# A change to a kernel

A Trainium2 kernel in Tile. Each change is traced through the code before it is run; then its result is given, and at the end why.

## The inputs

From the reference program:

~~~python
D_MODEL = 1024
BATCH = 1
SEQ = 512
DEPTH = 1
A_HEADS = 8
A_DK = 128
A_DV = D_MODEL // A_HEADS
A_QK = A_HEADS * A_DK
A_V = A_HEADS * A_DV
B_HEADS = 4
B_DK = (D_MODEL // 2) // B_HEADS
B_DV = D_MODEL // B_HEADS
B_QK = B_HEADS * B_DK
B_V = B_HEADS * B_DV
GLA_RANK = 16
GLA_TAU = 16.0
CHUNK = 64
N_EXPERTS = 32
TOP_K = 4
D_FF = D_MODEL
SWIGLU_LIMIT = 7.0
SWIGLU_ALPHA = 1.702
MOE_BLOCK = 128
PLE_DIM = 256
LN_EPS = 1e-5
RMS_EPS = 1e-6
DN_ALPHA = (2.0 * DEPTH) ** 0.25
DN_BETA = (8.0 * DEPTH) ** -0.25
IN_SIZES = (A_QK, A_QK, A_V, A_V, B_QK, B_QK, B_V, B_V, GLA_RANK, D_MODEL, D_MODEL)
D_IN = sum(IN_SIZES)
kernel_name = 'hybrid_hgrn2_gla_moe_block'
_first_inputs = setup_inputs
_narrow_inputs = setup_inputs
~~~

The reference program's inputs, by name, type and shape:

~~~text
x: float32 [1, 512, 1024]
p: float32 [1, 1, 512, 256]
emb_ln_g: float32 [1024]
emb_ln_b: float32 [1024]
hgrn_lb: float32 [2, 1024]
w_in: float32 [1, 1024, 9232]
w_gla_up: float32 [1, 16, 512]
b_gla_up: float32 [1, 512]
norm_a_g: float32 [1, 128]
norm_b_g: float32 [1, 256]
w_proj_a: float32 [1, 1024, 1024]
w_proj_b: float32 [1, 1024, 1024]
w_out: float32 [1, 1024, 1024]
ln_mix_g: float32 [1, 1024]
ln_mix_b: float32 [1, 1024]
w_router: float32 [1, 1024, 32]
b_router: float32 [1, 32]
w_gate_up: float32 [1, 32, 1024, 2048]
b_gate_up: float32 [1, 32, 2048]
w_down: float32 [1, 32, 1024, 1024]
b_down: float32 [1, 32, 1024]
w_ple_gate: float32 [1, 1024, 1024]
w_ple_proj: float32 [1, 256, 1024]
ln_moe_g: float32 [1, 1024]
ln_moe_b: float32 [1, 1024]
~~~

## The kernel

This version passes the check below. Parts that the changes do not touch are left out, as marked.

~~~python
import math
from contextlib import ExitStack, nullcontext
import concourse.bass as bass
import concourse.tile as tile
from concourse import mybir
from concourse._compat import with_exitstack
from concourse.masks import make_identity
F32 = mybir.dt.float32
F32R = mybir.dt.float32r
BF16 = mybir.dt.bfloat16
I32 = mybir.dt.int32
U32 = mybir.dt.uint32
# ... lines 13 to 16 left out
PSUM = bass.MemoryType.PSUM
DRAM = bass.MemoryType.DRAM
P = 128
S = 512
NT = S // P
D = 1024
KD = D // P
NE = 32
TOPK = 4
DFF = 1024
LIMIT = 7.0
SW_ALPHA = 1.702
LN_EPS = 1e-5
# ... lines 30 to 32 left out
OFF_QA, OFF_FA, OFF_IA, OFF_GA = 0, 1024, 2048, 3072
OFF_QB, OFF_KB, OFF_VB, OFF_RB = 4096, 4608, 5120, 6144
# ... lines 35 to 43 stand in the diff
RING3 = 2
# ... lines 45 to 54 stand in the diff
FETCH_AT = 3
AFTER = 2
# ... lines 57 to 70 stand in the diff
    v_, s_, g_, t_ = nc.vector, nc.scalar, nc.gpsimd, nc.tensor
    def col(vec, n):
        return vec.rearrange("(n p) -> p n", p=P)
    def rowb(vec):
# ... lines 75 to 77 left out
    dram = ctx.enter_context(tc.tile_pool(name="dram", bufs=1, space=DRAM))
# ... lines 79 to 83 left out
    h2_d = dram.tile([S, D], F32, name="h2_d")
    y_d = dram.tile([S + P, D], F32, name="y_d")
    b_d = dram.tile([3 * NE, 3 * D], BF16, name="b_d")
    const = ctx.enter_context(tc.tile_pool(name="const", bufs=1, side="left"))
    split = ctx.enter_context(tc.tile_pool(name="split", bufs=3, side="left"))
    ring = ctx.enter_context(tc.tile_pool(name="ring", bufs=3, side="left"))
    vg_pool = ctx.enter_context(tc.tile_pool(name="vg", bufs=3, side="left"))
    hT = ctx.enter_context(tc.tile_pool(name="hT", bufs=4, side="left"))
    psm = ctx.enter_context(tc.tile_pool(name="psm", bufs=4, space=PSUM))
# ... lines 93 to 96 left out
    sp = start.enter_context(tc.tile_pool(name="start", bufs=2, side="right"))
# ... lines 98 to 100 left out
        xt = sp.tile([P, D], F32, name="xt", tag="xt", bufs=4)
# ... lines 102 to 110 left out
            raw = ring.tile([P, 4, 512], F32, name="raw", tag="raw")
# ... lines 112 to 116 left out
    ident = const.tile([P, P], F32, name="ident")
    make_identity(nc, ident)
    mhalf = const.tile([P, NT], F32, name="mhalf")
    v_.memset(mhalf, -0.5)
    ones_f = const.tile([P, P], F32, name="ones_f")
    v_.memset(ones_f, 1.0)
    def broadcast_row(dst, row):
        for i in range(2):
            pt = psm.tile([P, 512], F32, name="pbr", tag="att")
            t_.matmul(pt, ones_f[0:1, :], row[:, i * 512:(i + 1) * 512], start=True, stop=True)
            s_.activation(dst[:, i * 512:(i + 1) * 512], pt, AF.Copy)
    ahead = [SPLIT_AHEAD]
# ... lines 129 to 136 stand in the diff
        return hi, lo
    def mm3(items):
        for ps, (xh, xl), (wh, wl), start, stop, keep in items:
            for x, st in ((xl, start), (xh, False)):
                t_.matmul(ps, wh if keep else x, x if keep else wh, start=st, stop=False)
        for ps, (xh, xl), (wh, wl), start, stop, keep in items:
            t_.matmul(ps, wl if keep else xh, xh if keep else wl, start=False, stop=stop)
    def project(ps_pool, wap, ncols, act, mode, evac, raws=(), tiles=range(NT)):
        blocks = range(ncols // P) if mode == "T" else tiles
# ... lines 146 to 148 left out
        ps = [ps_pool.tile([P, 512], F32, name="proj", tag="proj", bufs=4) for _ in blocks]
# ... lines 150 to 153 left out
                raw = ring.tile([P, kper, ncols], F32, name="raw", tag="raw")
# ... lines 155 to 171 left out
    def row_stats(pool, src, m=P, keep=lambda ins: ins, bufs=1):
        st = pool.tile([m, 2, 6], F32, name="ln_st", tag="ln_st")
        for i in range(2):
            keep(v_.bn_stats(st[:, i, :], src[:, i * 512:(i + 1) * 512]))
        mv = pool.tile([m, 2], F32, name="ln_mv", tag="ln_mv", bufs=bufs)
        keep(v_.bn_aggr(mv, st))
        rs = pool.tile([m, 1], F32, name="ln_rs", tag="ln_rs", bufs=bufs)
        keep(v_.tensor_scalar(rs, mv[:, 1:2], LN_EPS, None, op0=ALU.add))
        g_.tensor_tensor(rs, rs, mhalf[:m, 0:1], op=ALU.pow)
        return mv[:, 0:1], rs
    def normed(dst, src, stats, gb, bb, keep=lambda ins: ins):
        mean, rs = stats
        keep(v_.scalar_tensor_tensor(dst, src, mean, gb, op0=ALU.subtract, op1=ALU.mult))
        keep(v_.scalar_tensor_tensor(dst, dst, rs, bb, op0=ALU.mult, op1=ALU.add))
    def layer_norm(pool, dst, src, gb, bb, m=P):
# ... lines 187 to 193 left out
        for half in range(2):
            pt = psm.tile([P, 4, P], F32, name="pt", tag="att")
# ... lines 196 to 207 left out
    att = ExitStack()
# ... lines 209 to 216 left out
    g_.affine_select(cmask_f, ones_f, pattern=[[1, P]], base=0, channel_multiplier=-1,
                     compare_op=ALU.is_ge, fill=0.0)
# ... lines 219 to 260 left out
        first, last = bs[:, :, 0], bs[:, :, sub - 1]
        r2 = ap_.tile([P, ns], F32, name="r2", tag="r2")
        v_.tensor_tensor(r2, first, last, op=ALU.add)
# ... lines 264 to 268 left out
        s_.activation(qt, en, AF.Exp, scale=gs)
        s_.activation(en, en, AF.Exp, scale=-gs)
        v_.tensor_tensor(qt, qt, q, op=ALU.mult)
        v_.scalar_tensor_tensor(en, k, kmul, en, op0=ALU.mult, op1=ALU.mult)
# ... lines 273 to 303 left out
        for lv, half in enumerate((0, 1, 2, 4, 8, 16, 32, 64)):
# ... lines 305 to 383 left out
                po = psm.tile([P, 512], F32, name="po", tag="att")
# ... lines 385 to 404 left out
                pt = psm.tile([P, 512], F32, name="pt", tag="att")
# ... lines 406 to 439 left out
        bs, ks, qs, vg = {}, {}, {}, {}
# ... lines 441 to 458 left out
        st = {}
# ... lines 460 to 499 left out
        v_.tensor_reduce(fm, flags, axis=AX.X, op=ALU.max)
        v_.tensor_scalar(fm, fm, 1.0, None, op0=ALU.is_gt)
# ... lines 502 to 506 left out
    def join_a(oT):
        for c in range(2):
            gate = (gate_b, gt)[c]
            nc.sync.dma_start(gate, ga_d[4 * c:4 * c + 4].rearrange("i p t -> p i t"))
            def ev(i, ps):
                v_.tensor_tensor(gate[:, i, :], ps, gate[:, i, :], op=ALU.mult)
                if i % 2:
                    g_.dma_start(m1_d[4 * c + i - 1:4 * c + i + 1].rearrange("i p t -> p i t"), gate[:, i - 1:i + 1, :])
            project(psm, a["w_proj_a"][0][:, c * 512:(c + 1) * 512], 512, lambda k: oT[k], "T", ev)
# ... lines 516 to 523 stand in the diff
        v_.tensor_tensor(lrl[:, :, :16], lrw, f32(lrh[:, :, :16]), op=ALU.subtract)
        pl = psm.tile([P, 512], F32, name="pl", tag="proj", bufs=4)
        for k in range(KD):
# ... lines 527 to 532 left out
        bs, ks, qs, vg = {}, {}, {}, {}
        for h in range(4):
            pg = psm.tile([P, 512], F32, name="pg", tag="att")
# ... lines 536 to 559 left out
        st = {}
# ... lines 561 to 610 left out
    last = part_a(None, oTa)
# ... lines 612 to 619 left out
        for u, dst in enumerate((vt, gt)):
# ... lines 621 to 623 left out
    with tc.If(wide[0] > 0):
        with tc.tile_pool(name="rob", bufs=1, side="right") as rp:
# ... lines 626 to 648 left out
    rtc = ctx.enter_context(tc.tile_pool(name="rtc", bufs=1, side="right"))
    ep = ctx.enter_context(tc.tile_pool(name="ep", bufs=1, side="right"))
    h2x = ExitStack()
    h2p = h2x.enter_context(tc.tile_pool(name="h2p", bufs=1, side="right"))
    K4 = NT * TOPK
    brt = rtc.tile([1, NE], F32, name="brt")
    wrw = h2p.tile([P, KD, NE], F32, name="wrw")
    iota_e = rtc.tile([P, NE], F32, name="iota_e")
    iota_s = rtc.tile([P, P], F32, name="iota_s")
    pcol = rtc.tile([P, 1], F32, name="pcol")
# ... lines 659 to 667 stand in the diff
    tixf = rtc.tile([P, NT, TOPK], F32, name="tixf")
    mask = rtc.tile([P, NT, NE], F32, name="mask")
    mask_b = rtc.tile([P, NT, NE], BF16, name="mask_b")
# ... lines 671 to 683 stand in the diff
        nc.gpsimd.dma_start(wrw, a["w_router"][0].rearrange("(k p) e -> p k e", p=P))
        nc.gpsimd.dma_start(brt, a["b_router"][0].rearrange("(o e) -> o e", o=1))
        g_.iota(iota_e, pattern=[[1, NE]], base=0, channel_multiplier=0, allow_small_or_imprecise_dtypes=True)
# ... lines 687 to 710 stand in the diff
            for n in range(NT):
                t_.matmul(pv[:, e, :], ohs[:, n, e, :], ids[:, n, :], start=(n == 0), stop=(n == NT - 1))
        tb = pool.tile([P, ne, 3], F32, name="tb", tag="tb")
# ... lines 714 to 729 stand in the diff
        v_.tensor_tensor(ws, ws, tw[:, :, 2], op=ALU.add)
    def tables(pool, e0, ne, base, gi, si, ws, places):
# ... lines 732 to 739 stand in the diff
    s_.activation(sig_cap, sig_cap, AF.Sigmoid, scale=SW_ALPHA)
    brows = ep.tile([P, 3 * D], BF16, name="brows")
    bhl, bdl = brows[:, :2 * DFF], brows[:, 2 * DFF:]
    sel = ep.tile([P, NE], BF16, name="sel")
# ... lines 744 to 750 left out
    gb2 = h2p.tile([P, 2, D], F32, name="gb2")
# ... lines 752 to 781 left out
    plp = plx.enter_context(tc.tile_pool(name="plp", bufs=1, side="left"))
# ... lines 783 to 797 stand in the diff
    ohs_f = ep.tile([P, K4 * NE + NT * M], F32, name="ohs_f", tag="xg")
    oh = ohs_f[:, :K4 * NE].rearrange("p (k e) -> p k e", e=NE)
    ohf = ohs_f[:, K4 * NE:].rearrange("p (n m) -> p n m", m=M)
# ... lines 801 to 804 left out
    ohs0 = rtc.tile([P, NT, 4, P], BF16, name="ohs", tag="ohs")
    lg = psm.tile([P, 4, P], F32, name="plg", tag="att")[:, :, :NE]
    ppv = psm.tile([P, 4, P], F32, name="ppos", tag="att")[:, :, :NE]
# ... lines 808 to 810 left out
        for half in range(2):
            pt = psm.tile([P, 4, P], F32, name="pt", tag="att")
# ... lines 813 to 841 left out
    def place(n, halves=(0, 1)):
# ... lines 843 to 850 left out
    def embed(i):
        n = i % NT
        cs = slice(i // NT * P, (i // NT + 1) * P)
        if n == 0:
            raw = emb["gate"] = plp.tile([P, KD, P], F32, name="rawg", tag="rawg")
            nc.scalar.dma_start(raw, a["w_ple_gate"][0][:, cs].rearrange("(k q) c -> q k c", q=P))
            rawp = emb["proj"] = plp.tile([P, 2, P], F32, name="rawp")
            nc.scalar.dma_start(rawp, a["w_ple_proj"][0][:, cs].rearrange("(k q) c -> q k c", q=P))
            emb["out"] = plp.tile([P, NT, P], F32, name="stg")
        t = slice(n * P, (n + 1) * P)
        pg = psm.tile([P, 512], F32, name="ple", tag="att")
        for k in range(KD):
            t_.matmul(pg[:, :P], H2[:, k, t], emb["gate"][:, k, :], start=(k == 0), stop=(k == KD - 1))
        for k in range(2):
            t_.matmul(pg[:, P:2 * P], pT[:, k, t], emb["proj"][:, k, :], start=(k == 0), stop=(k == 1))
        dst = emb["out"][:, n, :]
        s_.activation(dst, pg[:, :P], AF.Sigmoid)
        v_.tensor_tensor(dst, pg[:, P:2 * P], dst, op=ALU.mult)
        if n == NT - 1:
            nc.gpsimd.dma_start(y_d[:S, cs].rearrange("(n q) c -> q n c", q=P), emb["out"], accum_op=ALU.add)
# ... lines 871 to 873 left out
        items = []
# ... lines 875 to 882 left out
        return {n: psm.tile([P, 512], F32, name="proj", tag="proj", bufs=4) for n in tiles}
    def add_out(c, ps):
        cs = slice(c * 512, (c + 1) * 512)
# ... lines 886 to 888 left out
        held, ps = [], out_banks((0, 1))
# ... lines 890 to 894 left out
        pt = psm.tile([P, 512], F32, name="pt", tag="att")
# ... lines 896 to 901 left out
    ps = out_banks((2, 3))
# ... lines 903 to 908 left out
    ps = out_banks((2, 3))
# ... lines 910 to 915 left out
    for n in (2, 3):
# ... lines 917 to 930 stand in the diff
    place(0)
# ... lines 932 to 938 left out
    place(2, (0,))
    chosen = choose(3, 4)
    place(2, (1,))
    low_after += [chosen] * 3
# ... lines 943 to 949 stand in the diff
        t2 = tmp.rearrange("p (e f) -> p e f", f=NE)
        v_.tensor_tensor(t2, key[:, None, :].to_broadcast([P, NE, NE]), key[:, :, None].to_broadcast([P, NE, NE]),
                         op=ALU.is_gt)
        v_.tensor_reduce(rank, t2, axis=AX.X, op=ALU.add)
        one = tmp[:, :NE]
        v_.tensor_tensor(one, rank, sel, op=ALU.mult)
        mine = rtc.tile([P, 1], F32, name="mine")
        v_.tensor_reduce(mine, one, axis=AX.X, op=ALU.add)
        v_.tensor_scalar(sel_by, ranks_c, mine, None, op0=ALU.is_equal)
# ... lines 959 to 967 left out
        v_.tensor_reduce(chosen_place, t3, axis=AX.X, op=ALU.add)
        v_.tensor_tensor(t3, oh, rank[:, None, :].to_broadcast([P, K4, NE]), op=ALU.mult)
        v_.tensor_reduce(chosen_rank, t3, axis=AX.X, op=ALU.add)
# ... lines 971 to 983 left out
    def first_tables():
        pc = psm.tile([P, 512], F32, name="pcnt", tag="att")
# ... lines 986 to 991 left out
        v_.tensor_tensor(cap, pc[:, :NE], cap, op=ALU.subtract)
        cm = rtc.tile([1, 1], F32, name="cm")
# ... lines 994 to 1010 stand in the diff
        v_.tensor_reduce(sm, ex, axis=AX.X, op=ALU.add)
# ... lines 1012 to 1025 stand in the diff
            s_.activation(tmp, hr[:, n, :], AF.Copy, scale=ALPHA)
            nc.scalar.dma_start(y_d[n * P:(n + 1) * P, :], tmp)
        nc.scalar.dma_start(y_d[S:], hr[:, 0, :])
    def more_experts(pool, ps_pool, e, gi_d, si_d, ws_d):
# ... lines 1030 to 1035 left out
        xg = pool.tile([P, D], F32, name="xgo", tag="xgo")
        g_.indirect_dma_start(out=xg, out_offset=None, in_=h2_d,
                              in_offset=bass.IndirectOffsetOnAxis(ap=ge, axis=0))
        def turned(src):
            dst = pool.tile([P, KD, P], F32, name="turned", tag="turned")
            for half in range(2):
                pt = ps_pool.tile([P, 4, P], F32, name="pto", tag="att")
                for j in range(4):
                    k = half * 4 + j
                    t_.transpose(pt[:, j, :], src[:, k * P:(k + 1) * P], ident)
                v_.tensor_copy(dst[:, half * 4:half * 4 + 4, :], pt)
            return dst
        xT = turned(xg)
        pg = [ps_pool.tile([P, 512], F32, name=f"pgo{i}", tag="proj", bufs=4) for i in range(4)]
# ... lines 1050 to 1069 left out
        po = [ps_pool.tile([P, 512], F32, name=f"poo{i}", tag="att") for i in range(2)]
        for k in range(KD):
            raw = pool.tile([P, D], F32, name="wdo", bufs=2)
# ... lines 1073 to 1075 left out
        og = pool.tile([P, D], F32, name="ogo")
        bt = pool.tile([P, D], F32, name="bdo")
        nc.sync.dma_start(bt, a["b_down"][0][de, :].to_broadcast([P, D]))
        for j in range(2):
            c = slice(j * 512, (j + 1) * 512)
            v_.tensor_tensor(og[:, c], po[j], bt[:, c], op=ALU.add)
            s_.activation(og[:, c], og[:, c], AF.Copy, scale=we)
# ... lines 1083 to 1128 stand in the diff
    def fetch_rows():
        for n in range(NT):
            fetched = nc.sync.dma_start(yts[n], y_d[n * P:(n + 1) * P, :])
        return fetched
    keep = tc.keep_in_program_order
    side = []
    def take_step():
        if side:
            side.pop(0)()
    def norm_steps():
        got = {}
        def first(n):
            mean, rs = got[n] = row_stats(ep, yts[n], keep=keep, bufs=NT + 1)
            if n in POOL_ROWS:
                g_.tensor_tensor(mean, mean, rs, op=ALU.mult)
                g_.tensor_scalar(mean, mean, -1.0, None, op0=ALU.mult)
        def second(n):
            if n in POOL_ROWS:
                shift, rs = got[n]
                keep(s_.activation(yts[n], yts[n], AF.Identity, scale=rs, bias=shift))
                g_.tensor_tensor(yts[n], yts[n], gb3, op=ALU.mult)
                g_.tensor_tensor(yts[n], yts[n], bb3, op=ALU.add)
            else:
                normed(yts[n], yts[n], got[n], gb3, bb3, keep)
            nc.sync.dma_start(out[n * P:(n + 1) * P, :], yts[n])
        def wait():
            pass
# ... lines 1156 to 1183 stand in the diff
        else:
            wg_e, wd_e = a["w_gate_up"][0][e:e + 1], a["w_down"][0][e:e + 1]
            pick = sel[:, e:e + 1]
# ... lines 1187 to 1190 left out
        if e == NE - 1:
            yr = rows_to_add_to(e)
# ... lines 1193 to 1295 stand in the diff
    plx.close()
    most = nc.values_load(over[0:1, 0:1], min_val=0, max_val=S)
    gi_d = dram.tile([NE, P], I32, name="gi_d")
# ... lines 1299 to 1306 stand in the diff
                             tixf.rearrange("p n k -> p (n k)")[:, :, None].to_broadcast([P, K4, NE]), op=ALU.is_equal)
            weight_parts(ohn)
# ... lines 1309 to 1311 left out
        for blk in range((S - SHORT_CAP + P - 1) // P):
            base = blk * P
            with tc.If(most > base):
                with tc.tile_pool(name="ov", bufs=1, side="left") as op:
                    gi = op.tile([P, NE], I32, name="gio")
# ... lines 1317 to 1325 left out
        with tc.tile_pool(name="fin", bufs=1, side="left") as fp:
            gb3 = fp.tile([P, D], F32, name="gb3")
            bb3 = fp.tile([P, D], F32, name="bb3")
# ... lines 1329 to 1353 left out
~~~

## The check

Each version is built for the chip and then run in the instruction-level simulator with its race detector on. The run must end, and the outputs must be finite and agree with the reference within bounds. A version can fail by a data race, a semaphore race, a deadlock, NaN or inf, wrong values, a read of memory that it has not written, or a refusal by the build. The simulator fills memory that was never written with NaN and refuses most reads of bytes that still belong to an earlier tile. Tile gives a tile its slot at its first write; tiles of one tag take their slots in the order in which the code first writes them, while other ready work may be reordered; a deadlock over slots is found when the kernel is built.

## Change 1, to the kernel above

~~~diff
--- before.py
+++ after.py
@@ -35,9 +35,11 @@
 OFF_LR, OFF_GTA, OFF_GTB = 7168, 7184, 8208
 RANGE_32 = 80.0
 RANGE_SUB = 140.0
+BLOCKS = ((0, 64), (64, 32))
 CAP = 96
 SHORT_CAP = 64
-SHORT = 12
+SHORT_AT = range(7, 32, 2)
+SHORT = len(SHORT_AT)
 FIXED = 2
 SPLIT_AHEAD = 300
 ORDER = "0gb1w2w3"
@@ -45,10 +47,7 @@
 FREE = 3
 LATE = 4
 TURN_AT = 3
-HALF_AT = 1
 TABLES_AT = 3
-TAB = 2
-LAST = 1
 NORM_AT = 17
 STEPS = "0 142 5367"
 POOL_ROWS = (0, 1)
@@ -57,14 +56,14 @@
 def f32(ap):
     return ap.bitcast(F32)
 def order_of_ranks():
-    n = NE - FIXED - 1
-    short = [i * SHORT // n != (i + 1) * SHORT // n for i in range(n)]
-    longer, shorter = iter(range(FIXED, NE - 1 - SHORT)), iter(range(NE - 1 - SHORT, NE - 1))
-    ranks = list(range(FIXED)) + [next(shorter if b else longer) for b in short] + [NE - 1]
-    return ranks, [False] * FIXED + short + [False]
+    short = [e in SHORT_AT for e in range(NE)]
+    longer, shorter = iter(range(NE - SHORT)), iter(range(NE - SHORT, NE))
+    return [next(shorter if b else longer) for b in short], short
 RANKS, IS_SHORT = order_of_ranks()
-def slots(e):
-    return SHORT_CAP if IS_SHORT[e] else CAP
+def blocks(e):
+    return [(i, first, n, P // n) for i, (first, n) in enumerate(BLOCKS[:1] if IS_SHORT[e] else BLOCKS)]
+def by_parts(rows, n):
+    return rows.rearrange("s (j d) -> (s j) d", j=n)
 @with_exitstack
 def block_kernel(ctx: ExitStack, tc: tile.TileContext, a: dict, out: bass.AP):
     nc = tc.nc
@@ -129,8 +128,8 @@
     low_after = []
     def split_parts(src, shape, tag="w"):
         with tc.high_priority(offset=ahead[0]):
-            hi = split.tile(shape, F32R, name="hi_" + tag, tag="hi")
-            lo = split.tile(shape, F32R, name="lo_" + tag, tag="lo")
+            both = split.tile([P, 2] + shape[1:], F32R, name="parts_" + tag, tag="parts")
+            hi, lo = both[:, 0], both[:, 1]
             s_.activation(hi, src, AF.Copy)
             with tc.issue_after(low_after.pop()) if low_after else nullcontext():
                 v_.tensor_tensor(lo, src, f32(hi), op=ALU.subtract)
@@ -516,8 +515,8 @@
     def part_b(lmask, oT, lead):
         lrw = ap_.tile([P, KD, 16], F32, name="lrw", tag="lrw", bufs=1)
         nc.sync.dma_start(lrw, w_in[:, OFF_LR:OFF_LR + 16].rearrange("(k p) c -> p k c", p=P))
-        lrh = split.tile([P, KD, P], F32R, name="lrh", tag="hi")
-        lrl = split.tile([P, KD, P], F32R, name="lrl", tag="lo")
+        lrs = split.tile([P, 2, KD, P], F32R, name="lrs", tag="parts")
+        lrh, lrl = lrs[:, 0], lrs[:, 1]
         v_.memset(f32(lrh), 0.0)
         v_.memset(f32(lrl), 0.0)
         s_.activation(lrh[:, :, :16], lrw, AF.Copy)
@@ -659,9 +658,9 @@
     dump = rtc.tile([P, 1], F32, name="dump")
     ones_b = rtc.tile([P, P], BF16, name="ones_b")
     tri = rtc.tile([P, P], BF16, name="tri")
-    gidx = rtc.tile([P, NE], I32, name="gidx")
-    sidx = rtc.tile([P, NE], I32, name="sidx")
-    wslot = rtc.tile([P, NE], F32, name="wslot")
+    gidx = rtc.tile([P, NE, 2], I32, name="gidx")
+    sidx = rtc.tile([P, NE, 2], I32, name="sidx")
+    wslot = rtc.tile([P, NE, 2], F32, name="wslot")
     over = rtc.tile([1, 1], I32, name="over")
     top = rtc.tile([P, NT, 8], F32, name="top")
     tix = rtc.tile([P, NT, 8], U32, name="tix")
@@ -671,13 +670,15 @@
     pos1 = rtc.tile([P, NT, NE], F32, name="pos1")
     place1 = rtc.tile([P, NT, NE], F32, name="place1")
     ranks_c = rtc.tile([P, NE], F32, name="ranks_c")
+    slot_of = rtc.tile([P, 2, P], BF16, name="slot_of")
+    row_mul = rtc.tile([P, 4], F32, name="row_mul")
+    row_add = rtc.tile([P, 4], F32, name="row_add")
     key = rtc.tile([P, NE], F32, name="key")
     key_c = rtc.tile([P, NE], F32, name="key_c")
     rank = rtc.tile([P, NE], F32, name="rank")
     order = rtc.tile([1, NE], I32, name="order")
     ex = rtc.tile([P, NT, TOPK], F32, name="ex")
-    before = rtc.tile([P, NT, LAST], F32, name="before")
-    others = rtc.tile([P, NT, LAST], F32, name="others")
+    token1 = rtc.tile([P, NT], F32, name="token1")
     ids = rtc.tile([P, NT, 3], BF16, name="ids")
     wparts = rtc.tile([P, NT, NE, 3], BF16, name="wparts")
     def routing_setup():
@@ -687,24 +688,37 @@
         g_.iota(iota_s, pattern=[[1, P]], base=1, channel_multiplier=0, allow_small_or_imprecise_dtypes=True)
         g_.iota(pcol, pattern=[[0, 1]], base=0, channel_multiplier=1, allow_small_or_imprecise_dtypes=True)
         v_.tensor_scalar(dump, pcol, float(S), None, op0=ALU.add)
+        v_.memset(row_add, 0.0)
+        for i, first, n, parts in blocks(0):
+            for c in (i, i + 2):
+                v_.memset(row_mul[:, c:c + 1], float(parts))
+            for j in range(parts):
+                r = slice(j * n, j * n + n)
+                v_.tensor_copy(slot_of[:, i, r], iota_s[:, first:first + n])
+                for c in (i, i + 2):
+                    v_.memset(row_add[r, c:c + 1], float(j))
         for i, r in enumerate(RANKS):
             g_.memset(ranks_c[:, i:i + 1], float(r))
         v_.tensor_scalar(key_c, iota_e, -1.0, float(NE), op0=ALU.mult, op1=ALU.add)
         for i in range(FIXED):
             v_.memset(key_c[:, i:i + 1], float((FIXED + 1 - i) * 32 * (S + 1) * 2))
-        v_.memset(key_c[:, NE - 1:], -float(32 * (S + 1) * 2))
         v_.memset(ones_b, 1.0)
         v_.tensor_scalar(tri, iota_s, -1.0, pcol, op0=ALU.add, op1=ALU.is_gt)
         for n in range(NT):
             v_.memset(ids[:, n, 0:1], float(n * P))
-            v_.tensor_scalar(others[:, n, :], pcol.to_broadcast([P, LAST]), float(n * P + 1), None, op0=ALU.add)
+            v_.tensor_scalar(token1[:, n:n + 1], pcol, float(n * P + 1), None, op0=ALU.add)
             v_.tensor_copy(ids[:, n, 1:2], pcol)
         v_.memset(ids[:, :, 2:3], 1.0)
     def one_hot_slots(ohs, n, e0, ne, base, places):
         v_.scalar_tensor_tensor(
             ohs[:, n], places[:, n, e0:e0 + ne, None].to_broadcast([P, ne, P]), float(-base),
             iota_s[:, None, :].to_broadcast([P, ne, P]), op0=ALU.add, op1=ALU.is_equal)
-    def table_rows(pool, ohs, ne, gi, si):
+    def block_slots(ohs, e0):
+        for n in range(NT):
+            for j in range(2):
+                v_.tensor_tensor(ohs[:, n, 2 * j:2 * j + 2], place1[:, n, e0 + j:e0 + j + 1, None].to_broadcast([P, 2, P]),
+                                 slot_of, op=ALU.is_equal)
+    def table_rows(pool, ohs, ne, gi, si, parts):
         pt = psm.tile([P, 512], F32, name="ptab", tag="att")
         pv = pt[:, :ne * 3].rearrange("p (e c) -> p e c", c=3)
         for e in range(ne):
@@ -714,16 +728,20 @@
         v_.tensor_copy(tb.rearrange("p e c -> p (e c)"), pt[:, :ne * 3])
         ti = pool.tile([P, ne], F32, name="ti", tag="ti")
         v_.tensor_tensor(ti, tb[:, :, 0], tb[:, :, 1], op=ALU.add)
-        v_.tensor_copy(gi, ti)
         em = pool.tile([P, ne], F32, name="em", tag="em")
         v_.tensor_scalar(em, tb[:, :, 2], -1.0, 1.0, op0=ALU.mult, op1=ALU.add)
-        v_.scalar_tensor_tensor(si, em, dump, ti, op0=ALU.mult, op1=ALU.add)
-    def table_weights(pool, ohs, e0, ne, ws):
+        v_.scalar_tensor_tensor(em, em, dump, ti, op0=ALU.mult, op1=ALU.add)
+        for rows, dst in ((ti, gi), (em, si)):
+            if parts:
+                v_.tensor_tensor(rows, rows, row_mul, op=ALU.mult)
+                v_.tensor_tensor(rows, rows, row_add, op=ALU.add)
+            v_.tensor_copy(dst, rows)
+    def table_weights(pool, ohs, e0, ne, per, ws):
         pt = psm.tile([P, 512], F32, name="ptab", tag="att")
         pv = pt[:, :ne * 3].rearrange("p (e c) -> p e c", c=3)
         for e in range(ne):
             for n in range(NT):
-                t_.matmul(pv[:, e, :], ohs[:, n, e, :], wparts[:, n, e0 + e, :], start=(n == 0), stop=(n == NT - 1))
+                t_.matmul(pv[:, e, :], ohs[:, n, e, :], wparts[:, n, e0 + e // per, :], start=(n == 0), stop=(n == NT - 1))
         tw = pool.tile([P, ne, 3], F32, name="tw", tag="tw")
         v_.tensor_copy(tw.rearrange("p e c -> p (e c)"), pt[:, :ne * 3])
         v_.tensor_tensor(ws, tw[:, :, 0], tw[:, :, 1], op=ALU.add)
@@ -732,8 +750,10 @@
         ohs = pool.tile([P, NT, ne, P], BF16, name="ohs", tag="ohs")
         for n in range(NT):
             one_hot_slots(ohs, n, e0, ne, base, places)
-        table_rows(pool, ohs, ne, gi, si)
-        table_weights(pool, ohs, e0, ne, ws)
+        table_rows(pool, ohs, ne, gi, si, False)
+        table_weights(pool, ohs, e0, ne, 1, ws)
+    def pair(t, e0):
+        return t[:, e0:e0 + 2, :].rearrange("p e i -> p (e i)")
     M = CAP
     sig_cap = ep.tile([P, 1], F32, name="sig_cap")
     v_.memset(sig_cap, LIMIT)
@@ -783,15 +803,7 @@
     moe2 = ExitStack()
     ring3 = moe2.enter_context(tc.tile_pool(name="ring3", bufs=RING3, side="right"))
     shp = moe2.enter_context(tc.tile_pool(name="shp", bufs=1, side="right"))
-    picks = [shp.tile([P, 2, SHORT_CAP], BF16, name=f"pick{i}") for i in range(2)]
-    for t in picks:
-        v_.memset(t, 0.0)
-    shift = shp.tile([P, P], F32R, name="shift")
-    v_.memset(f32(shift), 0.0)
-    v_.tensor_copy(shift[SHORT_CAP:, :SHORT_CAP], ident[SHORT_CAP:, SHORT_CAP:])
-    lows = [shp.tile([P, 512], F32R, name=f"lows{i}") for i in range(2)]
-    for t in lows:
-        v_.memset(f32(t[:SHORT_CAP, :]), 0.0)
+    xs, as_ = [shp.tile([P, KD, CAP], F32, name=f"turned{i}") for i in range(2)]
     pT = plp.tile([P, 2, S], F32, name="pT")
     ptile = ep.tile([P, NT, 256], F32, name="ptile", tag="xg")
     nc.gpsimd.dma_start(ptile, a["p"][0, 0].rearrange("(n q) d -> q n d", q=P))
@@ -917,14 +929,10 @@
         for m in range(1, 4):
             out_sums({n: ps[n]}, m, held[m], False, m == 3)
         add_out(0, {n: ps[n]})
-    xt, at = [hT.tile([P, 2, KD, M], F32R, name=f"turned{i}", tag="A") for i in range(2)]
-    for t in (xt, at):
-        g_.tensor_copy(t[:, 0, 0, :1], ones_f[:, :1])
     px = [psm.tile([P, 4, P], F32, name="px", tag="proj", bufs=4) for _ in range(2)]
-    zeros_b = rtc.tile([1, 512], BF16, name="zeros_b")
-    v_.memset(zeros_b, 0.0)
     def frame(half, start):
-        t_.matmul(px[half].rearrange("p k m -> p (k m)"), ones_b[0:1, :], zeros_b, start=start, stop=not start)
+        nothing, one = sel[0:1, 1:2].to_broadcast([1, P]), ones_b[0:1, 0:1].to_broadcast([1, 512])
+        t_.matmul(px[half].rearrange("p k m -> p (k m)"), nothing, one, start=start, stop=not start)
     frame(0, True)
     frame(1, True)
     choose(0, 2)
@@ -943,7 +951,6 @@
     for half in range(2):
         place(3, (half,))
         frame(half, False)
-    v_.tensor_copy(before, ppv[:, :, NE - LAST:])
     def sort_experts(pc):
         tmp = ep.tile([P, D], F32, name="tmp", tag="og")
         v_.scalar_tensor_tensor(key, pc, 32.0, key_c, op0=ALU.mult, op1=ALU.add)
@@ -994,17 +1001,8 @@
         v_.tensor_reduce(cm, cap[0:1, :], axis=AX.X, op=ALU.max)
         v_.tensor_scalar(cm, cm, 0.0, None, op0=ALU.max)
         v_.tensor_copy(over, cm)
-        le = slice(NE - LAST, NE)
-        cnt = rtc.tile([P, LAST], F32, name="cnt")
-        v_.tensor_copy(cnt, pc[:, le])
-        v_.tensor_tensor(others, others, before, op=ALU.subtract)
-        v_.tensor_tensor(others, others, cnt[:, None, :].to_broadcast([P, NT, LAST]), op=ALU.add)
-        v_.tensor_tensor(before, mask[:, :, le], others, op=ALU.mult)
-        v_.tensor_tensor(others, others, before, op=ALU.subtract)
-        v_.tensor_tensor(place1[:, :, le], place1[:, :, le], others, op=ALU.add)
-        for n in range(NT):
-            one_hot_slots(ohs0, n, 0, 4, 0, place1)
-        table_rows(rtc, ohs0, 4, gidx[:, :4], sidx[:, :4])
+        block_slots(ohs0, 0)
+        table_rows(rtc, ohs0, 4, pair(gidx, 0), pair(sidx, 0), True)
         v_.tensor_tensor(ex, top[:, :, :TOPK], top[:, :, 0:1].to_broadcast([P, NT, TOPK]), op=ALU.subtract)
         s_.activation(ex, ex, AF.Exp)
         sm = rtc.tile([P, NT], F32, name="sm")
@@ -1012,14 +1010,35 @@
         v_.reciprocal(sm, sm)
         v_.tensor_tensor(ex, ex, sm[:, :, None].to_broadcast([P, NT, TOPK]), op=ALU.mult)
         weight_parts(oh)
-        table_weights(rtc, ohs0, 0, 4, wslot[:, :4])
+        table_weights(rtc, ohs0, 0, 4, 2, pair(wslot, 0))
     def caps(dst):
-        v_.tensor_scalar(dst, rank, float(NE - 1 - SHORT), float(SHORT_CAP - CAP), op0=ALU.is_ge, op1=ALU.mult)
+        v_.tensor_scalar(dst, rank, float(NE - SHORT), float(SHORT_CAP - CAP), op0=ALU.is_ge, op1=ALU.mult)
         v_.tensor_scalar(dst, dst, float(CAP), None, op0=ALU.add)
-        v_.memset(dst[:, NE - 1:], float(CAP))
     def main_tables(e0):
-        es = slice(e0, e0 + 4)
-        tables(rtc, e0, 4, 0, gidx[:, es], sidx[:, es], wslot[:, es], place1)
+        ohs = rtc.tile([P, NT, 4, P], BF16, name="ohs", tag="ohs")
+        block_slots(ohs, e0)
+        table_rows(rtc, ohs, 4, pair(gidx, e0), pair(sidx, e0), True)
+        table_weights(rtc, ohs, e0, 4, 2, pair(wslot, e0))
+    def fill_last():
+        mine = rtc.tile([P, NT], F32, name="mine_f", tag="tw")
+        mine_b = rtc.tile([P, NT], BF16, name="mine_b")
+        place = place1[:, :, NE - 1]
+        v_.tensor_scalar(mine, place, 0.0, None, op0=ALU.is_gt)
+        v_.tensor_copy(mine_b, mine)
+        pm = psm.tile([P, 512], F32, name="plast", tag="att")
+        for n in range(NT):
+            for i in range(n):
+                t_.matmul(pm[:, n:n + 1], ones_b, mine_b[:, i:i + 1], start=(i == 0), stop=False)
+            t_.matmul(pm[:, n:n + 1], tri, mine_b[:, n:n + 1], start=(n == 0), stop=True)
+        for n in range(NT):
+            t_.matmul(pm[:, NT:NT + 1], ones_b, mine_b[:, n:n + 1], start=(n == 0), stop=(n == NT - 1))
+        counts = rtc.tile([P, NT + 1], F32, name="counts", tag="tb")
+        v_.tensor_copy(counts, pm[:, :NT + 1])
+        v_.tensor_tensor(token1, token1, counts[:, :NT], op=ALU.subtract)
+        v_.tensor_scalar(token1, token1, counts[:, NT:], None, op0=ALU.add)
+        v_.tensor_scalar(mine, mine, -1.0, 1.0, op0=ALU.mult, op1=ALU.add)
+        v_.tensor_tensor(token1, token1, mine, op=ALU.mult)
+        v_.tensor_tensor(place, place, token1, op=ALU.add)
     def scaled_rows():
         for n in range(NT):
             tmp = ep.tile([P, D], F32, name="tmp", tag="og")
@@ -1083,46 +1102,38 @@
         g_.indirect_dma_start(out=y_d, out_offset=bass.IndirectOffsetOnAxis(ap=se, axis=0), in_=og,
                               in_offset=None, compute_op=ALU.add)
     units = [vg_pool] * 2 + [ring3] * RING3 + [vg_pool] + [ring] * 3
-    units += [hT] * 2 + [gb2.rearrange("p j d -> p (j d)")]
+    units += [split] * 3 + [hT] * 4 + [gb2.rearrange("p j d -> p (j d)")]
     units += [hr[:, 2 * i:2 * i + 2, :].rearrange("p j d -> p (j d)") for i in range(2)]
     ctr = [0]
     def unit(src):
         u = units[ctr[0] % len(units)]
         ctr[0] += 1
-        if u in (vg_pool, ring, ring3, hT):
-            raw = u.tile(list(src.shape), F32, name="raw", tag="A" if u is hT else "raw")
+        if u in (vg_pool, ring, ring3, hT, split):
+            raw = u.tile(list(src.shape), F32, name="raw", tag={hT: "A", split: "parts"}.get(u, "raw"))
         else:
             raw = u if len(src.shape) == 2 else u.rearrange("p (j d) -> p j d", j=src.shape[1])
         load = nc.sync.dma_start(raw, src)
         if FREE <= ctr[0] <= len(units):
             tc.keep_in_program_order(load)
         return raw
-    def halve(pt, th, tl, m, half):
-        ks = slice(half * 4, half * 4 + 4)
-        s_.activation(th[:, ks, :m], pt[:, :, :m], AF.Copy)
-        v_.tensor_tensor(tl[:, ks, :m], pt[:, :, :m], f32(th[:, ks, :m]), op=ALU.subtract)
-    def transposed(src, th, tl, m, half):
+    def gather(e):
+        xg = ep.tile([P, D // 2 + D // 4], F32, name="xg", tag="xg")
+        for i, first, n, parts in blocks(e):
+            g_.indirect_dma_start(out=columns_of(xg, i), out_offset=None, in_=by_parts(h2_d, parts),
+                                  in_offset=bass.IndirectOffsetOnAxis(ap=gidx[:, e, i:i + 1], axis=0))
+        return xg
+    def columns_of(t, i):
+        return t[:, :D // 2] if i == 0 else t[:, D // 2:]
+    def turned(src, dst, block, cs):
+        i, first, n, parts = block
         pt = psm.tile([P, 4, P], F32, name="ptr", tag="att")
-        for j in range(4):
-            t_.transpose(pt[:, j, :m], src[:, j * P:(j + 1) * P], ident[:m, :m])
-        halve(pt, th, tl, m, half)
-    def gather(e):
-        m = slots(e)
-        xg = ep.tile([m, D], F32, name="xg", tag="xg")
-        g_.indirect_dma_start(out=xg, out_offset=None, in_=h2_d,
-                              in_offset=bass.IndirectOffsetOnAxis(ap=gidx[:m, e:e + 1], axis=0))
-        return xg
-    def parts_of(t, e):
-        if not IS_SHORT[e]:
-            return t[:, 0], t[:, 1]
-        both = side_by_side(t)
-        return both[:, :, 0, :], both[:, :, 1, :]
-    def side_by_side(t):
-        flat = t.rearrange("p a k m -> p (a k m)")[:, :KD * 2 * SHORT_CAP]
-        return flat.rearrange("p (k a m) -> p k a m", k=KD, a=2)
+        for j, c in enumerate(cs):
+            t_.transpose(pt[:, j, :], columns_of(src, i)[:, c * P:(c + 1) * P], ident)
+        s_.activation(dst[:, :, first:first + n].rearrange("p (j c) t -> p c j t", j=parts)[:, cs[0]:cs[-1] + 1],
+                      pt[:, :len(cs), :].rearrange("p c (j t) -> p c j t", j=parts), AF.Copy)
     def turn_tokens(xg, e):
-        for half in range(2):
-            transposed(xg[:, half * 512:(half + 1) * 512], *parts_of(xt, e), slots(e), half)
+        for block in blocks(e):
+            turned(xg, xs, block, range(KD // block[3]))
     def spread(dst, vec):
         nc.sync.dma_start(bb3[0:1, :], vec.rearrange("(o d) -> o d", o=1))
         broadcast_row(dst, bb3[0:1, :])
@@ -1156,28 +1167,54 @@
         side.extend([wait] * NORM_AT)
         for c in STEPS:
             side.append(wait if c == " " else lambda c=c: (first if c < "4" else second)(int(c) % 4))
-    def rows_of(e):
-        return bass.IndirectOffsetOnAxis(ap=sidx[:M, e:e + 1], axis=0)
+    def rows_of(e, i):
+        return bass.IndirectOffsetOnAxis(ap=sidx[:, e, i:i + 1], axis=0)
     def rows_to_add_to(e):
-        yr = ep.tile([M, D], F32, name="yr", tag="xg")
-        g_.indirect_dma_start(out=yr, out_offset=None, in_=y_d, in_offset=rows_of(e))
+        yr = ep.tile([P, D // 2], F32, name="yr", tag="xg")
+        g_.indirect_dma_start(out=yr, out_offset=None, in_=by_parts(y_d, 2), in_offset=rows_of(e, 0))
         return yr
-    def last_rows(e, po, yr):
+    def half_rows(dst, src):
         for j in range(2):
-            c = slice(j * 512, (j + 1) * 512)
-            keep(v_.scalar_tensor_tensor(yr[:, c], po[j][:M, :], wslot[:M, e:e + 1], yr[:, c], op0=ALU.mult, op1=ALU.add))
-        stats = row_stats(ep, yr, M, keep, NT + 1)
+            r = slice(j * SHORT_CAP, (j + 1) * SHORT_CAP)
+            s_.activation(dst[r, :], src[r, j * 512:(j + 1) * 512], AF.Copy)
+    def last_rows(e, po, yr, gain2, bias2):
+        keep(v_.scalar_tensor_tensor(yr, po, wslot[:, e, 0:1], yr, op0=ALU.mult, op1=ALU.add))
+        st = ep.tile([P, 6], F32, name="last_st")
+        mv = ep.tile([P, 2], F32, name="last_mv")
+        keep(v_.bn_stats(st, yr))
+        keep(v_.bn_aggr(mv, st))
+        pb = psm.tile([P, 512], F32, name="pboth", tag="att")[:, :2]
+        t_.matmul(pb, mean_of_two, mv, start=True, stop=True)
+        mr = ep.tile([P, 2], F32, name="last_mr")
+        keep(v_.tensor_tensor(mv[:, 0:1], mv[:, 0:1], pb[:, 0:1], op=ALU.subtract))
+        keep(v_.tensor_tensor(mv[:, 0:1], mv[:, 0:1], mv[:, 0:1], op=ALU.mult))
+        keep(v_.scalar_tensor_tensor(mr[:, 1:2], mv[:, 0:1], LN_EPS, pb[:, 1:2], op0=ALU.add, op1=ALU.add))
+        keep(v_.tensor_copy(mr[:, 0:1], pb[:, 0:1]))
+        g_.tensor_tensor(mr[:, 1:2], mr[:, 1:2], mhalf[:, 0:1], op=ALU.pow)
         while side:
             take_step()
-        normed(yr, yr, stats, gb3[:M], bb3[:M], keep)
-        g_.indirect_dma_start(out=out, out_offset=rows_of(e), in_=yr, in_offset=None)
+        normed(yr, yr, (mr[:, 0:1], mr[:, 1:2]), gain2, bias2, keep)
+        g_.indirect_dma_start(out=by_parts(out, 2), out_offset=rows_of(e, 0), in_=yr, in_offset=None)
     yts = [H2[:, 2 * n:2 * n + 2, :].rearrange("p k t -> p (k t)") for n in range(NT)]
     gb3 = pT.rearrange("p k t -> p (k t)")
     bb3 = plp.tile([P, D], F32, name="bb3", tag="rawg")
     done = []
+    def embeds(e):
+        while len(done) < min(e + 1 + (e >= NE - 7) + (e >= NE - 5), NE):
+            embed(len(done))
+            done.append(e)
+    def products(block, ps, x, w, start=False, stop=False, cs=None, closed=False):
+        i, first, n, parts = block
+        for j in range(parts):
+            cols = w.rearrange("p m (j c) -> p m j c", j=parts)[:, :, j, :]
+            m, c = cols.shape[1:]
+            dst = ps[j * n:(j + 1) * n, :m * c].rearrange("p (m c) -> p m c", m=m)
+            if cs is not None:
+                dst, cols = dst[:, :, cs], cols[:, :, cs]
+            t_.matmul(dst, x, cols, start=start, stop=stop, skip_group_check=closed)
     def expert(e):
-        m, short = slots(e), IS_SHORT[e]
-        if RANKS[e] != e or FIXED <= e < NE - 1:
+        short = IS_SHORT[e]
+        if e >= FIXED:
             number = nc.values_load(order[0:1, e:e + 1], engines=[mybir.EngineType.SP], min_val=0, max_val=NE - 1)
             wg_e, wd_e = a["w_gate_up"][0][bass.ds(number, 1)], a["w_down"][0][bass.ds(number, 1)]
             pick = sel_by[:, e:e + 1]
@@ -1193,103 +1230,124 @@
             fetched = fetch_rows()
             norm_steps()
         xg = gather(e + 1) if 0 < e < NE - 1 else None
-        if short:
-            picked = picks[e % 2]
-            s_.activation(picked[:, 0, :], pick.to_broadcast([P, SHORT_CAP]), AF.Copy)
-            pick = picked.rearrange("p a m -> p (a m)")
-        else:
-            pick = pick.to_broadcast([P, m])
-        rows = P if short else m
-        def biases(ps, src):
-            for i, t in enumerate(ps):
-                t_.matmul(t[:rows, :], pick, src[:, i * 512:(i + 1) * 512], start=True, stop=False)
-        pg = [psm.tile([P, 512], F32, name="pg", tag="proj", bufs=4) for i in range(4)]
-        biases(pg, bhl)
-        sgs = rtc.tile([m, 2, 512], F32, name="sgs", tag="ohs")
-        def activate(j):
-            sg, up = sgs[:, j, :], ep.tile([m, 512], F32, name="up", tag="up")
-            s_.activation(sg, pg[j][:m, :], AF.Sigmoid, scale=SW_ALPHA)
-            v_.tensor_scalar(up, pg[2 + j][:m, :], LIMIT + 1.0, 1.0 - LIMIT, op0=ALU.min, op1=ALU.max)
-            v_.scalar_tensor_tensor(sg, sg, sig_cap[:m], up, op0=ALU.min, op1=ALU.mult)
-            v_.scalar_tensor_tensor(sg, pg[j][:m, :], LIMIT, sg, op0=ALU.min, op1=ALU.mult)
-        def halves(wh, wl, j):
-            return wh[:, j * 512:(j + 1) * 512], wl[:, j * 512:(j + 1) * 512]
-        def products(t, k, items, last):
-            if short:
-                both = side_by_side(t)[:, k].rearrange("p a m -> p (a m)")
-                for part in range(2):
-                    for ps, w in items:
-                        t_.matmul(ps, both, w[part], start=False, stop=last and part == 1)
-            else:
-                mm3([(ps[:m, :], (t[:, 0, k, :m], t[:, 1, k, :m]), w, False, last, False) for ps, w in items])
-        def join(ps):
-            if short:
-                for t, low in zip(ps, lows):
-                    s_.activation(low[SHORT_CAP:, :], t[SHORT_CAP:, :], AF.Copy)
-                    t_.matmul(t, shift, low, start=False, stop=True, skip_group_check=True)
+        first, *more = blocks(e)
+        bias_up = bhl.rearrange("p (m c) -> p m c", m=2)
+        bias_down = bdl.rearrange("p (m c) -> p m c", m=1)
+        def tokens(t, k, block):
+            return t[:, k, block[1]:block[1] + block[2]]
+        def up(k, raw, **how):
+            w = raw.rearrange("p (m c) -> p m c", m=2)
+            for i in range(2):
+                products(first, pg[i], tokens(xs, k, first), w[:, i:i + 1], **how)
+                take_step()
+        def up_more(k, raw, **how):
+            for block in more:
+                products(block, pq, tokens(xs, k, block), raw.rearrange("p (m c) -> p m c", m=2), **how)
+        pg = [psm.tile([P, 512], F32, name="pg", tag="proj", bufs=4) for i in range(2)]
+        for i in range(2):
+            products(first, pg[i], pick.to_broadcast([P, first[2]]), bias_up[:, i:i + 1], True)
+        for block in more:
+            pq = psm.tile([P, 512], F32, name="pq", tag="proj", bufs=4)
+            products(block, pq, pick.to_broadcast([P, block[2]]), bias_up, True)
+        sgs = rtc.tile([P, D // 2 + D // 4], F32, name="sgs", tag="ohs")
+        def activate(gate, up, dst, n):
+            tmp = ep.tile([P, n], F32, name="up", tag="up")
+            s_.activation(dst, gate, AF.Sigmoid, scale=SW_ALPHA)
+            v_.tensor_scalar(tmp, up, LIMIT + 1.0, 1.0 - LIMIT, op0=ALU.min, op1=ALU.max)
+            v_.scalar_tensor_tensor(dst, dst, sig_cap, tmp, op0=ALU.min, op1=ALU.mult)
+            v_.scalar_tensor_tensor(dst, gate, LIMIT, dst, op0=ALU.min, op1=ALU.mult)
         late = []
         for k in range(KD):
             if e == 0 and k == TABLES_AT:
                 first_tables()
                 xg = gather(1)
+                main_tables(2)
             raw = unit(rows_up(k))
+            late.append((k, raw))
             if k < KD - LATE:
-                for h in range(2):
-                    wh, wl = split_parts(raw[:, h * D:(h + 1) * D], [P, D])
-                    products(xt, k, [(pg[2 * h + j], halves(wh, wl, j)) for j in range(2)], False)
-                    take_step()
-            else:
-                late.append((k, raw))
-        for j in range(2):
+                up(k, raw)
+                if k % 2:
+                    for old in late:
+                        up_more(*old)
+                    late = []
+        if short:
+            for h in range(2):
+                cs = slice(h * 256, (h + 1) * 256)
+                for k, raw in late:
+                    up(k, raw, cs=cs, stop=k == KD - 1, closed=h == 1)
+                activate(pg[0][:, cs], pg[1][:, cs], sgs[:, cs], 256)
+            turned(sgs, as_, first, range(2))
+        else:
             for k, raw in late:
-                wh, wl = split_parts(raw.rearrange("p (h j c) -> p h j c", h=2, j=2)[:, :, j, :], [P, 2, 512])
-                products(xt, k, [(pg[2 * h + j], (wh[:, h, :], wl[:, h, :])) for h in range(2)], k == KD - 1)
-                take_step()
-            join([pg[j], pg[2 + j]])
-            activate(j)
-            if j == 0:
-                transposed(sgs[:, 0, :], *parts_of(at, e), m, 0)
+                up(k, raw, stop=k == KD - 1)
+            activate(pg[0], pg[1], sgs[:, :512], 512)
+            for k, raw in late:
+                up_more(k, raw, stop=k == KD - 1)
+            activate(pq[:, :256], pq[:, 256:], sgs[:, 512:], 256)
+            turned(sgs, as_, first, range(4))
         if e == NE - 2:
             spread(gb3, a["ln_moe_g"][0])
+            gain2 = plp.tile([P, NT, P], F32, name="stg").rearrange("p n c -> p (n c)")
+            last_gain.append(gain2)
+            half_rows(gain2, gb3)
         if e == NE - 1:
             spread(bb3, a["ln_moe_b"][0])
         while len(done) < min(e + 1 + (e >= NE - 7) + (e >= NE - 5), NE):
             embed(len(done))
             done.append(e)
-        po = [psm.tile([P, 512], F32, name="po", tag="att") for i in range(2)]
-        biases(po, bdl)
-        for u in range(4):
-            if e == NE - 1 and u >= FETCH_AT:
+        po = psm.tile([P, 512], F32, name="po", tag="att")
+        products(first, po, pick.to_broadcast([P, first[2]]), bias_down, True)
+        for block in more:
+            turned(sgs, as_, block, range(2))
+            pq = psm.tile([P, 512], F32, name="pq", tag="att")
+            products(block, pq, pick.to_broadcast([P, block[2]]), bias_down, True)
+        todo = []
+        for i, u in enumerate((0, 2, 1, 3) if short else range(4)):
+            if e == NE - 1 and i >= FETCH_AT:
                 with tc.issue_after(fetched.ins):
                     raw = unit(rows_down(u))
             else:
                 raw = unit(rows_down(u))
-            if u == HALF_AT:
-                transposed(sgs[:, 1, :], *parts_of(at, e), m, 1)
-            if u == TURN_AT and xg is not None:
+            if short and i == 1:
+                turned(sgs, as_, first, range(2, 4))
+            if i == TURN_AT and xg is not None:
                 turn_tokens(xg, e + 1)
             for h in range(2):
-                k = 2 * u + h
-                wh, wl = split_parts(raw[:, h, :], [P, D])
-                products(at, k, [(po[j], halves(wh, wl, j)) for j in range(2)], k == KD - 1)
+                products(first, po, tokens(as_, 2 * u + h, first), raw[:, h:h + 1, :], stop=i == 3 and h == 1)
                 take_step()
-        join(po)
-        og = ep.tile([m, D], F32, name="og", tag="og")
-        for j in range(2):
-            s_.activation(og[:, j * 512:(j + 1) * 512], po[j][:m, :], AF.Copy, scale=wslot[:m, e:e + 1])
+                todo.append((2 * u + h, raw[:, h:h + 1, :]))
+            if i % 2:
+                for block in more:
+                    for k, w in todo:
+                        products(block, pq, tokens(as_, k, block), w, stop=k == KD - 1)
+                todo = []
+        og = ep.tile([P, D // 2 + D // 4], F32, name="og", tag="og")
+        for i, _, n, parts in blocks(e):
+            s_.activation(columns_of(og, i), (po, pq)[i][:, :D // parts] if i else po, AF.Copy, scale=wslot[:, e, i:i + 1])
         if e == NE - 1:
+            bias2 = xs.rearrange("p k t -> p (k t)")[:, :D // 2]
+            half_rows(bias2, bb3)
             while len(side) > AFTER:
                 take_step()
-            last_rows(e, po, yr)
+            last_rows(e, po, yr, last_gain[0], bias2)
             return og
-        g_.indirect_dma_start(out=y_d, out_offset=bass.IndirectOffsetOnAxis(ap=sidx[:m, e:e + 1], axis=0),
-                              in_=og, in_offset=None, compute_op=ALU.add)
+        for i, _, n, parts in blocks(e):
+            g_.indirect_dma_start(out=by_parts(y_d, parts), out_offset=rows_of(e, i), in_=columns_of(og, i), in_offset=None,
+                                  compute_op=ALU.add)
+    last_gain = []
+    mean_of_two = shp.tile([P, P], F32, name="mean_of_two")
+    for j in range(2):
+        for i in range(2):
+            r, c = (slice(x * SHORT_CAP, (x + 1) * SHORT_CAP) for x in (j, i))
+            g_.tensor_scalar(mean_of_two[r, c], ident[r, r], 0.5, None, op0=ALU.mult)
     for half in range(2):
-        halve(px[half], xt[:, 0], xt[:, 1], M, half)
+        s_.activation(xs[:, half * 4:half * 4 + 4, :], px[half][:, :, :M], AF.Copy)
     scaled_rows()
     for e in range(NE):
-        if e % 4 == TAB and e + 4 - TAB < NE:
-            main_tables(e + 4 - TAB)
+        if e % 2 == 0 and 0 < e < NE - 2:
+            if e == NE - 4:
+                fill_last()
+            main_tables(e + 2)
         og = expert(e)
     moe2.close()
     h2x.close()
@@ -1299,8 +1357,8 @@
     si_d = dram.tile([NE, P], I32, name="si_d")
     ws_d = dram.tile([NE, P], F32, name="ws_d")
     with tc.If(most > 0):
-        g_.indirect_dma_start(out=y_d, out_offset=bass.IndirectOffsetOnAxis(ap=sidx[:M, NE - 1:NE], axis=0),
-                              in_=og, in_offset=None, compute_op=ALU.add)
+        g_.indirect_dma_start(out=by_parts(y_d, 2), out_offset=bass.IndirectOffsetOnAxis(ap=sidx[:, NE - 1, 0:1], axis=0),
+                              in_=og[:, :D // 2], in_offset=None, compute_op=ALU.add)
         with tc.tile_pool(name="ovc", bufs=1, side="left") as oc:
             ohn = oc.tile([P, K4, NE], F32, name="ohn")
             v_.tensor_tensor(ohn, iota_e[:, None, :].to_broadcast([P, K4, NE]),
~~~

### Trace

**Step 1. Hunks in diff order.**
- Constants: `BLOCKS`, `SHORT_AT` (7, 9 … 31, so `SHORT` = 13). `HALF_AT`, `TAB`, `LAST` go. `NORM_AT = 17` and `STEPS` stay.
- new body of `order_of_ranks`; `blocks`, `by_parts` replace `slots`. Position 31 becomes short.
- `split_parts` and `lrs`: one tile, tag `parts`, instead of `hi`/`lo`.
- `gidx`, `sidx`, `wslot` become [P, 32, 2]. New `slot_of`, `row_mul`, `row_add`, `token1`.
- Table builders gain block slots, row scaling and `per`.
- `shp`: `xs`, `as_` replace `picks`, `shift`, `lows`.
- `frame` takes zeros from `sel`.
- `first_tables`, `caps`, `main_tables`, and a new `fill_last`.
- `units` gains `split` x3 and `hT` x4.
- `gather`, `turned`, `last_rows`, `half_rows` work on half and quarter rows.
- `expert`: fp32 products in column blocks, and a new loop for short experts with `take_step()` inside `up`.
- Driver loop and overflow scatter.

**Step 2. Split tiles and units.** `[P, 2] + shape[1:]` with D = 1024 is 8 KiB, equal to the old 4 + 4. A unit of 2048 F32 words is also 8 KiB. Printed experts no longer call `split_parts`, so the slots are released by earlier projections. Expert 0 consumes units 0 to 11 and expert 1 begins at unit 12. No cycle shows in the printed lines.

**Step 3. Index tables.** `slot_of[:, 0]` is 1..64 twice, and `slot_of[:, 1]` is 65..96 four times. Both are exact in bf16. `row_mul` is [2, 4, 2, 4] and `row_add` is the part number. Does a dump row leave `y_d`? The largest is (512 + 127)·2 + 1 = 1279 of 1280, and (639)·4 + 3 = 2559 of 2560. In bounds. `pair(gidx, e0)` is [P, 4], ordered expert then block, as `block_slots` writes `2*j:2*j+2`. `e0 + e // per` picks the right weights.

**Step 4. Table timing.** Expert 0 builds tables 0, 1 in `first_tables` and 2, 3 in `main_tables(2)`. Expert 1 gathers 2, and expert 3 gathers 4, built before expert 2. At e = 28 `fill_last` runs, then tables 30, 31. `ohs`, `sgs` share a tag, but `sgs` is first written after the k loop, so the order holds.

**Step 5. `fill_last`.** For n = 1: `ones_b` with start, then `tri` with stop. This gives the exclusive count of earlier chosen tokens. Each column's group finishes before the next start clears the bank's bits. The Trainium skill's PSUM page says only the bits are cleared, not the data, so finished columns survive. Unchosen tokens get place token + 1 − before + total, all distinct.

**Step 6. Column blocks.** `dst = ps[j * n:(j + 1) * n, ...]` starts at partitions 0, 64 or 0, 32, 64, 96. These are the column tile positions the tensor engine page lists. The PSUM page limits a start's clearing to the quadrants written, so part 1's start leaves part 0 alone. `pq` uses 2·256 = 512 columns, one bank.

**Step 7. `turned`.** Block 0: chunk c, part j goes to k = 4j + c. `range(2)` yields k = 0, 1, 4, 5, matching down order u = 0, 2. `range(2, 4)` at i = 1 yields 2, 3, 6, 7 before u = 1, 3. Block 1 has two chunks per part. `late` at the end holds k = 4..7. Correct.

**Step 8. `last_rows`.** `mean_of_two` sums partitions t and t + 64 at 0.5, so the variance is mean variance plus the squared offset. Each vector instruction has at most one PSUM input. `gain2` takes the `stg` slot at e = 30; the embeds end at e = 29, where the minimum reaches 32.

**Step 9. Steps of the last expert.** With e = 31, `norm_steps()` fills `side` before the k loop: 17 waits, then `0`, blank, `1`, `4`, `2`, blank, `5`, `3`, `6`, `7`. `4` is `second(0)`. Where is it taken now? `up` ends each of two trips with `take_step()`. For k = 0..3 that is 8 steps. Position 31 is short, so the late part runs `for h in range(2)` over four k with two steps each: h = 0 takes steps 9 to 16, h = 1 takes 17 to 24. In h = 1: k = 4 takes 17, 18; k = 5 takes 19, 20; k = 6 takes 21. Item 21 is `second(0)`. The old up phase took 2·4 + 2·4 = 16, all waits, so the first real step fell into the down loop.

**Step 10. What `second(0)` reads.** Row 0 is in `POOL_ROWS`, so it issues `g_.tensor_tensor(yts[n], yts[n], bb3, op=ALU.add)` over all of `bb3` [P, 1024]. Who wrote it? At e = 30, `spread(gb3, a["ln_moe_g"][0])` only sends the gain into `bb3[0:1, :]` and broadcasts into `gb3`. The full write is `spread(bb3, a["ln_moe_b"][0])` at `if e == NE - 1:`, which stands after the k loop and thus after step 24. Tile takes dependencies in code order, so this read follows only the one-row write; the later broadcast becomes a write that waits for the read. Partitions 1 to 127 were never written as `bb3`. The slot, tag `rawg`, held the embedding gate weights before, so those bytes belong to an earlier tile. `second(1)`, item 24, reads the same.

**Step 11. Can anything close it?** `first(0)` at step 18 and `gb3` are sound: `gb3` is fully broadcast at e = 30. For `bb3` the printed lines hold no other writer; lines 1187 to 1190 are left out, standing between the weight choice and the last expert's setup, and are not guessed at.

**Step 12. Remaining places.** `frame` reads `sel[0, 1]`, whose fill is in left-out lines. `shp` grows by 6656 − 5120 = 1536 bytes while `zeros_b` gives 1024 back in `rtc`; no total can be formed. The two scatters per long expert share dump bytes, but both name `y_d`, and Tile orders them. The overflow scatter uses 128 distinct half rows.

**Step 13. Weighing.** Arithmetic, tables and PSUM use hold up. The early bias read is independent of schedule, since it follows from emission order: 24 steps now precede the broadcast of `bb3` instead of 16. The forecast is a refused read of bytes not written under `bb3`, in the last expert's normalisation of row block 0.

Verdict before the run: it reads memory that it has not written, or goes out of bounds (chance of passing: 7 in 100).

### Result

The version read memory that it had not written, or went out of bounds.

~~~text
RuntimeError: Attempt to read data for sbuf tensor bb3_9909 (id: 1208) accessed memory that's potentially conflicting with
  - rawg_16317 (line 867, id: 1734)
~~~

## Trying a fix

Steps 9 and 10 found this. `bb3_9909` (id 1208) is the tile read; `rawg_16317` (line 867, id 1734) is the earlier owner of the bytes. The repair can put step item `4`, and thus `5`, beyond the 24 now taken; eight more waits do so and restore the old distance.

~~~diff
--- before.py
+++ after.py
@@ -49,5 +49,5 @@
 TURN_AT = 3
 TABLES_AT = 3
-NORM_AT = 17
+NORM_AT = 25
 STEPS = "0 142 5367"
 POOL_ROWS = (0, 1)
~~~

With 25 waits, `first(0)` is item 26 and `second(0)` item 29, both in the down loop after `spread(bb3, ...)`. Of 35 items 32 are taken in the loops, one by the `AFTER` loop and two in `last_rows`, the same tail as before the change. No space is added. The main risk is a second fault hidden by the first, in `last_rows`, the left-out lines or the numerical bounds. Chance of passing: 82 in 100.

The patched version passed the check.

The check passed, so no second fault shows in it; the patched version was not run on a chip. It cures the fault: the two full reads of the bias now follow its broadcast. It gives up the overlap of the first statistics with the last expert's up phase, which the version before the change did not have either. No line of the change is undone. The margin remains a hand count, and no other printed place shows the slip.

## Why change 1 failed

The rule, a read of bytes still belonging to an earlier tile, is the check's. Before the change the up phase of the last expert took 2·4 + 2·4 = 16 steps, fewer than the 17 leading waits, so no queued read could precede the broadcast of the bias.

A chip would be harmed too: Tile orders by code order, so rows of blocks 0 and 1 would get gate weights, and the gain on partition 0, as bias (not run).

The trace in hindsight. Steps 9 and 10 decided it, and the message's pair of tiles is the pair step 10 predicted. Step 1 has a false line: "`hT` x4" as a gain; the list already had `[hT] * 2`, so it gained two. The other recounted numbers hold, among them 1279, 2559 and 6656 − 5120 = 1536. The failing run closes step 11's doubt: lines 1187 to 1190, left out, do not write the whole of `bb3` before that read. Step 12's `sel` fill and space total rested on lines not printed; the patched version passed with both as they stand.

To carry over. When a loop that pops queued work is reshaped, recount the pops before each tile write that the queued work depends on. Where a dependent item would now come first, add leading waits or move the write ahead of it.
